# A change to a kernel

A Trainium2 kernel in Tile. Each change is traced through the code before it is run; then its result is given, and at the end why.

## The inputs

From the reference program:

~~~python
D_MODEL = 1024
BATCH = 1
SEQ = 512
DEPTH = 2
GRID_W = 64
CHUNK = 128
EPS = 1e-6
MIX_WIDTH = D_MODEL
RET_HEADS = 8
RET_DH = (MIX_WIDTH // 2) // RET_HEADS
RET_WIDTH = RET_HEADS * RET_DH
ROPE_BASE = 10000.0
NA_HEADS = 8
NA_DH = (MIX_WIDTH // 2) // NA_HEADS
NA_WIDTH = NA_HEADS * NA_DH
NA_WIN_R = 8
NA_WIN_C = 16
NA_QBLK = 16
AB_IN_DIM = 4 * RET_WIDTH + 3 * NA_WIDTH
SSD_INNER = 2 * D_MODEL
SSD_HEADDIM = 64
SSD_HEADS = SSD_INNER // SSD_HEADDIM
SSD_GROUPS = 4
SSD_HPG = SSD_HEADS // SSD_GROUPS
SSD_STATE = 128
SSD_CONV = 5
SSD_XBC = SSD_INNER + 2 * SSD_GROUPS * SSD_STATE
SSD_IN_DIM = SSD_INNER + SSD_XBC + 2 * SSD_HEADS
FFN_DIM = 2816
FFN_CONV = 3
N_EVEN = (DEPTH + 1) // 2
N_ODD = DEPTH // 2
CHUNK_2 = 64
N_MIXERS = 4
N_A = len(range(0, DEPTH, N_MIXERS))
N_B = len(range(1, DEPTH, N_MIXERS))
N_C = len(range(2, DEPTH, N_MIXERS))
N_D = len(range(3, DEPTH, N_MIXERS))
Q_BLOCK = 128
MLA_HEADS = 16
MLA_NOPE = 64
MLA_ROPE = 32
MLA_V = 64
def setup_inputs(seed=0):
    out = dict(first_inputs(seed))
    for name, value in second_inputs(seed + 1).items():
        if name != "x":
            out[name + "_2"] = value
    return out
def setup_inputs(seed=0):
    import zlib
    import numpy as np
    out = dict(_drawn_inputs(seed))
    spreads = {}
    factors = {'c_conv_b': 2.952,
     'norm_mix_2': 6.07,
     'norm_ffn_2': 3.682,
     'mla_q_norm_2': 8.0,
     'mla_kv_norm_2': 8.0,
     'mla_q_gain_2': 8.0,
     'mla_k_gain_2': 8.0,
     'mlstm_head_norm_2': 8.0}
    for name, (base, spread) in spreads.items():
        noise = np.random.default_rng([zlib.crc32(name.encode()), seed]).standard_normal(out[name].shape)
        drawn = base * np.exp(spread * noise) if base else spread * noise
        out[name] = __import__('jax').numpy.asarray(drawn.astype(out[name].dtype))
    for name, factor in factors.items():
        out[name] = (out[name] * factor).astype(out[name].dtype)
    return out
~~~

## The kernel

This version passes the check below. Parts that the changes do not touch are left out, as marked.

~~~python
from collections import deque
from contextlib import ExitStack
from itertools import islice
import numpy as np
import concourse.bacc as bacc
import concourse.bass as bass
import concourse.tile as tile
from concourse import mybir
from concourse.bass_utils import run_bass_kernel_spmd
F32 = mybir.dt.float32
F32R = mybir.dt.float32r
BF16 = mybir.dt.bfloat16
I32 = mybir.dt.int32
AF = mybir.ActivationFunctionType
ALU = mybir.AluOpType
AX = mybir.AxisListType
PSUM = bass.MemoryType.PSUM
DRAM = bass.MemoryType.DRAM
P = 128
S = 512
D = 1024
KB = D // P
FF = 2816
FB = FF // P
MF = 4096
NEG = -1.0e30
EPS = 1e-6
SLOT = 516
NSLOT = 78
WU = 10
def _layout(items):
    at, off = {}, 0
    for name, width in items:
        at[name] = (off, off + width)
        off += width
    return at, off
PRM_ITEMS = (
# ... lines 38 to 42 left out
PRM, NPRM = _layout(PRM_ITEMS)
CST_ITEMS = [("id", 128), ("up", 128), ("low", 128), ("lowi", 128), ("mup", 128), ("mlow", 128), ("mmla", 128),
             ("hind", 2), ("sel4", 16), ("m01", 2), ("cos2", 64), ("sin2", 64), ("nsin2", 64)]
CST, NCST = _layout(CST_ITEMS)
# ... lines 47 to 52 left out
    def put(name, v):
        a, b = CST[name]
        cst[:, a:b] = v
# ... lines 56 to 95 left out
def _cols(v):
    return np.asarray(v).reshape(-1, P).T
def _packT(w, cols=None):
    w = np.asarray(w)
    if cols is not None:
        w = w[:, cols]
    k, n = w.shape
    return w.reshape(k // P, P, n // P, P).transpose(2, 1, 0, 3).reshape(n // P, P, k)
def _packN(w, ncols, kper):
    w = np.asarray(w)
    k, n = w.shape
    v = w.reshape(k // (P * kper), kper, P, n // ncols, ncols).transpose(3, 0, 2, 1, 4)
    return v.reshape(n // ncols, k // (P * kper), P, kper * ncols)
def pack(i):
# ... lines 110 to 153 left out
    a["w_if"] = _packT(i["mlstm_w_if_2"][0], np.tile(np.arange(8), 16))
    a["w_o3"] = _packT(i["mlstm_w_o_2"][0])
    prm = np.zeros((P, NPRM), np.float32)
    def put(name, v):
        s, e = PRM[name]
        prm[:, s:e] = v
    gs = [i["norm_mix_pre"][0], i["norm_mix_post"][0], i["norm_ffn_pre"][0], i["norm_ffn_post"][0],
          i["norm_mix_pre"][1], i["norm_mix_post"][1], i["norm_ffn_pre"][1], i["norm_ffn_post"][1],
          i["norm_mix_2"][0], i["norm_ffn_2"][0], i["norm_mix_2"][1], i["norm_ffn_2"][1]]
    for n, g in enumerate(gs):
        put(f"g{n}", _cols(g))
    for l in range(2):
# ... lines 166 to 172 left out
    put("dtb", np.tile(i["c_dt_bias"][0].reshape(64), 2)[:, None])
# ... lines 174 to 176 left out
    put("bif", np.tile(i["mlstm_b_if_2"][0], 16)[:, None])
    put("lg", i["ab_ret_decay_logit"][0].reshape(1, 16))
    put("alog", i["c_a_log"][0].reshape(1, 64))
    for n in "qk":
        g = i[f"mla_{n}_gain_2"][0]
        put(n + "gain", g[None, 64:])
        put(n + "gc", np.concatenate([g[:64], np.ones(64, np.float32)])[:, None])
    a["prm"] = prm
    return {k: np.ascontiguousarray(v) for k, v in a.items()}
def weave(main, fill, ratio=1.0, rest=True):
    tm = tf = 0.0
    live = True
    for c in main:
        tm += c
        while live and tf < tm * ratio:
            try:
                tf += next(fill)
            except StopIteration:
                live = False
        yield c
    if live and rest:
        yield from fill
def chain(*gens):
    for g in gens:
        yield from g
def drain(*gens):
    for g in gens:
        for _ in g:
            pass
class Post:
    def __init__(self, net, st, g, xd, tag, tail, steps):
        self.net, self.st, self.g, self.xd, self.tag = net, st, g, xd, tag
        self.tail, self.steps = tail, steps
        self.x = []
        self.at = [0, 0]
        self.rb = [None, None]
    def stats(self, hf):
        tbs = range(2 * hf, 2 * hf + 2)
        self.rc = self.net.rcol(self.st["sq"], D, f"{self.tag}{hf}", tbs)
    def rows(self, hf):
        self.rb[hf] = self.net.bcast(self.rc, range(2 * hf, 2 * hf + 2))
    def apply(self, hf, upto):
        n = self.net
        hs = slice(hf * S // 2, (hf + 1) * S // 2)
        for k in range(self.at[hf], upto):
            m, x = self.st["m"][k][:, hs], self.x[k][:, hs]
            n.nc.vector.scalar_tensor_tensor(out=m, in0=m, scalar=n.p(self.g)[:, k:k + 1], in1=self.rb[hf][:, hs],
                                             op0=ALU.mult, op1=ALU.mult)
            n.nc.vector.tensor_add(x, x, m)
            if k == KB - 1:
                n.brel(self.rb[hf])
            if hf:
                n.rel(self.st["m"][k])
        self.at[hf] = max(upto, self.at[hf])
    def finish(self, firsts):
        n = self.net
        self.x.extend(n.reload(self.xd))
        drain(self.tail(0))
        W = []
        for i, _ in enumerate(self.tail(1)):
            if i % self.steps[2] == 0 and len(W) < len(firsts):
                W.append(n.wload_s(firsts[len(W)]))
            if i == self.steps[0]:
                self.stats(0)
# ... lines 241 to 244 left out
    def ready(self, hf, k):
        if hf == 0:
            self.apply(0, min(k + 2, KB))
            if k == 2:
                self.stats(1)
                self.net.rel(self.st["sq"])
            if k == 5:
                self.rows(1)
            if k == KB - 1:
                self.apply(1, 1)
        else:
            self.apply(1, min(k + 2, KB))
class Net:
    def __init__(self, ctx, tc, a):
        self.tc, self.nc, self.a = tc, tc.nc, a
        nc = self.nc
        def pool(name, bufs, **k):
            return ctx.enter_context(tc.tile_pool(name=name, bufs=bufs, **k))
# ... lines 263 to 273 left out
        self.prm = self.cp.tile([P, NPRM], F32, name="prm")
        self.cst = self.cp.tile([P, NCST], F32, name="cst")
        self.ones = self.cp.tile([P, P], F32, name="ones")
        self.idb = self.cp.tile([P, P], BF16, name="idb")
        self.mlab = self.cp.tile([P, P], BF16, name="mlab")
        self.mupb = self.cp.tile([P, P], BF16, name="mupb")
        self.mlowb = self.cp.tile([P, P], BF16, name="mlowb")
        self.sel = self.cp.tile([P, 64], F32R, name="sel")
        self.sel4 = self.cp.tile([P, 16], F32R, name="sel4")
    def consts(self):
        nc = self.nc
        nc.sync.dma_start(out=self.cst, in_=self.a["cst"])
        nc.sync.dma_start(out=self.prm[:, 96:], in_=self.a["prm"][:, 96:])
        nc.vector.tensor_copy(self.idb, self.c("id"))
        nc.vector.tensor_copy(self.mlab, self.c("mmla"))
        nc.vector.tensor_copy(self.mupb, self.c("mup"))
        nc.vector.tensor_copy(self.mlowb, self.c("mlow"))
        nc.vector.tensor_copy(self.sel4, self.c("sel4"))
        nc.vector.tensor_add(self.sel, self.c("id")[:, 0:64], self.c("id")[:, 64:128])
    def p(self, name):
        s, e = PRM[name]
        return self.prm[:, s:e]
    def c(self, name):
        s, e = CST[name]
        return self.cst[:, s:e]
    def T(self, *shape, dt=F32):
        shape = shape or (S,)
        i = self.slots.popleft()
        self.low = min(self.low, len(self.slots))
        self.n += 1
        full = self.sp.tile([P, SLOT], dt, tag=f"S{i}", name=f"v{self.n}")
        w = int(np.prod(shape))
        t = full[:, :w]
        if len(shape) == 2:
            t = t.rearrange("p (a b) -> p a b", b=shape[1])
        elif len(shape) == 3:
            t = t.rearrange("p (a b c) -> p a b c", b=shape[1], c=shape[2])
        self.own[id(t)] = (i, t)
        return t
    def R(self, *shape):
        return self.T(*shape, dt=F32R)
    def rel(self, *ts):
        for t in ts:
            if isinstance(t, (list, tuple)):
                self.rel(*t)
            else:
                self.slots.append(self.own.pop(id(t))[0])
    def bank(self):
        i = self.banks.popleft()
        self.n += 1
        t = self.pp.tile([P, S], F32, tag=f"B{i}", name=f"b{self.n}")
        self.own[id(t)] = (i, t)
        return t
    def brel(self, *ts):
        for t in ts:
            self.banks.append(self.own.pop(id(t))[0])
    def sm(self, tag, *shape, bufs=None):
        w = int(np.prod(shape))
        t = self.mp.tile([P, w], F32, tag=tag, name=f"{tag}_{self.n}", bufs=bufs)
        self.n += 1
        if len(shape) == 2:
            t = t.rearrange("p (a b) -> p a b", b=shape[1])
        elif len(shape) == 3:
            t = t.rearrange("p (a b c) -> p a b c", b=shape[1], c=shape[2])
        return t
    def split(self, src, scale=None):
        hi, lo = self.R(), self.R()
        self.split_to(hi, lo, src, scale)
        return hi, lo
    def split_to(self, hi, lo, src, scale=None):
        nc = self.nc
        if scale is None:
            nc.scalar.activation(hi, src, AF.Copy)
            nc.vector.tensor_sub(lo, src, hi.bitcast(F32))
        else:
            nc.scalar.activation(hi, src, AF.Copy, scale=scale)
            nc.vector.scalar_tensor_tensor(out=lo, in0=src, scalar=scale, in1=hi.bitcast(F32),
                                           op0=ALU.mult, op1=ALU.subtract)
    def sub(self, out, x, y):
        self.nc.vector.tensor_sub(out, x, y)
    def pool_add(self, out, x, y):
        self.nc.gpsimd.tensor_add(out, x, y)
    def wload(self, src, dma_lo=False):
        nc = self.nc
        w = src.shape[-1]
        self.n += 1
        raw = self.wp.tile([P, 1024], F32, tag="raw", name=f"wr{self.n}")[:, :w]
        hi = self.wp.tile([P, 1024], F32R, tag="whi", name=f"wh{self.n}")[:, :w]
        lo = self.wp.tile([P, 1024], F32R, tag="wlo", name=f"wl{self.n}")[:, :w]
        nc.sync.dma_start(out=raw, in_=src)
        if dma_lo:
            nc.scalar.activation(lo, raw, AF.Copy, scale=-1.0)
            nc.gpsimd.dma_start(out=lo, in_=src, accum_op=ALU.add)
            nc.scalar.activation(hi, raw, AF.Copy)
# ... lines 368 to 371 left out
    def mm3(self, ps, lh, ll, rh, rl, start, stop):
        mm = self.nc.tensor.matmul
        mm(ps, lh, rh, start=start, stop=False)
        mm(ps, lh, rl, start=False, stop=False)
        mm(ps, ll, rh, start=False, stop=stop)
    def wload_s(self, src):
        w = src.shape[-1]
        self.n += 1
        raw = self.wp.tile([P, 1024], F32, tag="raw", name=f"wr{self.n}")[:, :w]
        self.nc.sync.dma_start(out=raw, in_=src)
        return [self.split(raw[:, j:j + S]) for j in range(0, w, S)]
    def gemm_T(self, w, n0, n1, kb, X, evac, dma_lo=False):
        xh, xl = X
        for n in range(n0, n1):
# ... lines 386 to 400 left out
            yield 0.648 * kn
    def gemm_N(self, w, kper, nc_, kb, X, evac, before=None, keep=False):
        xh, xl = X
        ps = [self.bank() for _ in range(4)]
        for ch in range(kb // kper):
            wh, wl = self.wload(w[ch])
            for kk in range(kper):
                k = ch * kper + kk
                if before:
                    before(k)
                s = slice(kk * nc_, (kk + 1) * nc_)
                for tb in range(4):
                    t = slice(tb * P, (tb + 1) * P)
                    self.mm3(ps[tb][:, :nc_], xh[k][:, t], xl[k][:, t], wh[:, s], wl[:, s], k == 0, k == kb - 1)
            if ch == kb // kper - 1:
                evac(ps)
                if not keep:
                    self.brel(*ps)
            yield 2.592 * kper
    def colsum(self, sqs, rhs=None, tbs=range(4)):
        b = self.bank()
        rhs = self.ones[:, 0:2] if rhs is None else rhs
        v = b[:, 0:8].rearrange("p (a b) -> p a b", b=2)
        for n, sq in enumerate(sqs):
            for tb in tbs:
                self.nc.tensor.matmul(v[:, tb, :], sq[:, tb * P:(tb + 1) * P], rhs,
                                      start=n == 0 and tb == tbs[0], stop=n == len(sqs) - 1 and tb == tbs[-1])
        return b, v
    def rsqrt(self, out, src, scale):
        nc = self.nc
        shape = list(out.shape)[1:]
        w = int(np.prod(shape))
        v, t = self.sm(f"nv{w}", *shape, bufs=2), self.sm(f"nt{w}", *shape, bufs=2)
        nc.vector.tensor_scalar(out=v, in0=src, scalar1=scale, scalar2=EPS, op0=ALU.mult, op1=ALU.add)
        nc.vector.tensor_scalar(out=t.bitcast(I32), in0=v.bitcast(I32), scalar1=1, scalar2=None,
                                op0=ALU.logical_shift_right)
        nc.vector.tensor_scalar(out=out.bitcast(I32), in0=t.bitcast(I32), scalar1=-1, scalar2=0x5F3759DF,
                                op0=ALU.mult, op1=ALU.add)
        for _ in range(3):
            nc.vector.tensor_mul(t, out, out)
            nc.vector.scalar_tensor_tensor(out=t, in0=t, scalar=-0.5, in1=v, op0=ALU.mult, op1=ALU.mult)
            nc.vector.scalar_tensor_tensor(out=out, in0=t, scalar=1.5, in1=out, op0=ALU.add, op1=ALU.mult)
    def rcol(self, sqs, dim, tag, tbs=range(4)):
        b, v = self.colsum(sqs, None, tbs)
        r = self.sm(tag, 4, bufs=1)
        s = slice(tbs[0], tbs[-1] + 1)
        self.rsqrt(r[:, s], v[:, s, 0], 1.0 / dim)
        self.brel(b)
        return r
    def bcast(self, col, tbs=range(4)):
        b = self.bank()
        for tb in tbs:
            self.nc.tensor.transpose(b[:, tb * P:(tb + 1) * P], col[:, tb:tb + 1].to_broadcast([P, P]), self.c("id"))
        return b
    def bcast_sb(self, col):
        b = self.bcast(col)
        t = self.T()
        self.nc.scalar.activation(t, b, AF.Copy)
        self.brel(b)
        return t
    def softplus(self, out, v, w):
        nc = self.nc
        t = [self.T(w) for _ in range(4)]
        u, s, s2, q = t
        nc.vector.scalar_tensor_tensor(out=u, in0=v, scalar=-1.0, in1=v, op0=ALU.mult, op1=ALU.min)
        nc.scalar.activation(u, u, AF.Exp)
        nc.vector.tensor_scalar_add(s, u, 2.0)
        nc.vector.reciprocal(s, s)
        nc.vector.tensor_mul(s, s, u)
        nc.vector.tensor_mul(s2, s, s)
        nc.vector.tensor_scalar_mul(q, s2, 1.0 / 17)
        for k in (15, 13, 11, 9, 7, 5, 3):
            nc.vector.scalar_tensor_tensor(out=q, in0=q, scalar=1.0 / k, in1=s2, op0=ALU.add, op1=ALU.mult)
        nc.vector.scalar_tensor_tensor(out=q, in0=q, scalar=1.0, in1=s, op0=ALU.add, op1=ALU.mult)
        nc.vector.tensor_scalar(out=s, in0=v, scalar1=0.0, scalar2=0.5, op0=ALU.max, op1=ALU.mult)
        nc.vector.tensor_add(q, q, s)
        nc.vector.tensor_scalar_mul(out, q, 2.0)
        self.rel(t)
    def enter(self, xs, g, tag, firsts, more, at=(3, 1)):
        X, sqs = ([], []), []
        ps = [self.bank() for _ in firsts]
        if isinstance(xs, list):
            x, halves = xs, [slice(0, S)]
            W = [self.wload_s(w) for w in firsts]
            ready = None
        else:
            x, halves = xs.x, [slice(0, S // 2), slice(S // 2, S)]
            W = xs.finish(firsts)
            ready = xs.ready
        for n, hs in enumerate(halves):
            for k in range(KB):
                if ready:
                    ready(n, k)
                if n == 0:
                    X[0].append(self.R())
                    X[1].append(self.R())
                h, l = X[0][k][:, hs], X[1][k][:, hs]
                self.split_to(h, l, x[k][:, hs], self.p(g)[:, k:k + 1])
                for w, b in zip(W, ps):
                    wh, wl = w[k // 4]
                    s = slice(k % 4 * P, (k % 4 + 1) * P)
                    self.mm3(b[:, hs], wh[:, s], wl[:, s], h, l, k == 0, k == KB - 1)
                self.square(sqs, x[k][:, hs], k, hs)
        self.rel(W)
        for n, w in enumerate(more):
            b = self.bank()
            wh, wl = self.wload(w)
            for k in range(KB):
                s = slice(k * P, (k + 1) * P)
                self.mm3(b, wh[:, s], wl[:, s], X[0][k], X[1][k], k == 0, k == KB - 1)
                if n == 0 and k == at[0]:
                    rc = self.rcol(sqs, D, tag)
                    self.rel(sqs)
                if n == 1 and k == at[1]:
                    rb = self.bcast_sb(rc)
            ps.append(b)
        return x, X, rc, rb, ps
    def square(self, sqs, src, n, hs=slice(0, S)):
        if n == 0:
            if not sqs:
                sqs.append(self.T())
            self.nc.scalar.activation(sqs[0][:, hs], src, AF.Square)
        else:
            sq = self.T()
            self.nc.scalar.activation(sq[:, hs], src, AF.Square)
            self.pool_add(sqs[0][:, hs], sq[:, hs], sqs[0][:, hs])
            self.rel(sq)
    def flush(self, ps, evac):
        for n, b in enumerate(ps):
            evac(n, b)
            self.brel(b)
    def spill(self, x, name):
        d = self.dp.tile([KB, P, S], F32, name=name)
        for k in range(KB):
            self.nc.sync.dma_start(out=d[k], in_=x[k])
        self.rel(x)
        return d
    def reload(self, xd):
        x = []
        for k in range(KB):
            t = self.T()
            self.nc.sync.dma_start(out=t, in_=xd[k])
            x.append(t)
        return x
    def evac_m(self, st):
        def f(n, ps, hs=slice(0, S)):
            self.square(st["sq"], ps[:, hs], n, hs)
            if len(st["m"]) <= n:
                st["m"].append(self.T())
            self.nc.vector.tensor_copy(st["m"][n][:, hs], ps[:, hs])
        return f
    def gemm_tail(self, w, n0, n1, kb, X, evac):
        W = {}
# ... lines 554 to 570 left out
        return run
    def first_rows(self, x, xd, g, X, sqs):
        def f(k):
            for n in range(2) if k == 0 else range(k + 1, min(k + 2, KB)):
                self.nc.sync.dma_start(out=x[n], in_=xd[n])
            h, l = self.split(x[k], self.p(g)[:, k:k + 1])
            X[0].append(h)
            X[1].append(l)
            self.square(sqs, x[k], k)
        return f
    def mixer0(self, x, xd):
        nc = self.nc
        LR, LN, M0, M1, M2 = 2, 2, 0.7, 1.4, 0.8
        X, sqs = ([], []), []
        cs0, ramp, ramp2 = self.T(NCS0), self.T(), self.T(256)
        held = []
# ... lines 587 to 596 left out
        rc = self.rcol(sqs, D, "rc0")
        self.rel(sqs, x)
        rb = self.bcast_sb(rc)
# ... lines 600 to 613 left out
        for tb in range(4):
# ... lines 615 to 661 left out
        O = [None] * 8
# ... lines 663 to 695 left out
        def decays(h):
            E, e2 = self.T(4, P), self.T(2, P)
            nc.scalar.activation(E[:, 2], ramp2[:, 0:P], AF.Exp, scale=lg[:, 8 + h:9 + h])
            nc.scalar.activation(E[:, 1], ramp2[:, P:], AF.Exp, scale=lg[:, h:h + 1])
            nc.scalar.activation(e2[:, 0, :], cs0[:, 256:384], AF.Exp, scale=lg[:, h:h + 1])
            nc.scalar.activation(e2[:, 1, :], cs0[:, 384:512], AF.Exp, scale=lg[:, 8 + h:9 + h])
            for j in (0, 3):
                nc.gpsimd.tensor_mul(E[:, j], e2[:, 0, :], e2[:, 1, :])
            self.rel(e2)
            tabs[h] = E
# ... lines 706 to 747 left out
        def gn_stats(p):
            sq, ys = gn[p]
            b, v = self.colsum([sq], self.c("hind"))
            self.rel(sq)
            rs = self.sm("grs", 4, 2)
            self.rsqrt(rs, v, 1.0 / 64)
            self.brel(b)
            re = self.T(4, 2, 64)
            nc.vector.tensor_copy(re.rearrange("p a b c -> p (a b) c"),
                                  rs.rearrange("p a b -> p (a b)").unsqueeze(2).to_broadcast([P, 8, 64]))
            gn[p] = re, ys
        def gn_apply(p):
            re, ys = gn[p]
            b = self.bank()
            for tb in range(4):
                nc.tensor.transpose(b[:, tb * P:(tb + 1) * P], re[:, tb].rearrange("p a b -> p (a b)"), self.c("id"))
            t = self.T()
            nc.vector.scalar_tensor_tensor(out=t, in0=ys, scalar=self.p("gn")[:, p:p + 1], in1=b,
                                           op0=ALU.mult, op1=ALU.mult)
            self.brel(b)
            self.rel(re, ys)
            O[p] = t
# ... lines 770 to 789 left out
        rg = [None] * 4
        def rgev(n, ps):
            t = self.T()
            nc.vector.tensor_mul(t, ps, rb)
            s = self.T()
            nc.scalar.activation(s, t, AF.Silu)
            nc.vector.tensor_mul(s, s, O[n])
            self.rel(t, O[n])
            O[n] = self.split(s)
            self.rel(s)
# ... lines 800 to 827 left out
                        nc.tensor.transpose(b[:, j * P:(j + 1) * P], src[:, j * P:(j + 1) * P], self.c("id"))
# ... lines 829 to 861 left out
        def na_turn(p, hf, hh):
            e = ss.pop((p, hf, hh))
            b = self.bank()
            for j in range(4):
                nc.tensor.transpose(b[:, j * P:(j + 1) * P],
                                    e.rearrange("p a b -> p (a b)")[:, j * P:(j + 1) * P], self.c("id"))
            self.rel(e)
            pt = self.T(4, P)
            nc.scalar.activation(pt.rearrange("p a b -> p (a b)"), b, AF.Copy)
            self.brel(b)
            pts[p, hf, hh] = pt
# ... lines 873 to 896 left out
        def neighbours():
            unit = [(p, hf, hh) for p in range(4) for hf in range(2) for hh in range(2)]
            for u in range(16 + LN + 1):
                if u < 16:
                    na_score(*unit[u])
                if 0 <= u - LN < 16:
                    na_turn(*unit[u - LN])
                if u - LN >= 1:
                    na_value(*unit[u - LN - 1])
                yield 2.6
        def nag(p):
            yield from self.gemm_T(self.a["w_na"], 3 * p, 3 * p + 3, KB, X, naev)
# ... lines 909 to 918 left out
        st = {"m": [], "sq": []}
# ... lines 920 to 923 left out
    def ffn(self, x, l):
        nc = self.nc
        wu = self.a[f"w_up{l}"]
        x, X, rc, rb, ps = self.enter(x, f"g{4 * l + 2}", f"rcf{l}", [wu[0], wu[1], wu[2], wu[3]], [wu[4], wu[5]])
# ... lines 928 to 930 left out
        H = ([], [])
# ... lines 932 to 953 left out
        st = {"m": [], "sq": []}
# ... lines 955 to 957 left out
    def ssd(self, x):
# ... lines 959 to 961 left out
        x, X, rc, rb, ps = self.enter(x, "g4", "rc1", [self.a["w_dt"][0], wz[0], wz[1]],
                                  [wz[2], wz[3]])
# ... lines 964 to 975 left out
                nc.tensor.transpose(b[:, tb * P:(tb + 1) * P], t[:, tb * P:(tb + 1) * P], self.c("id"))
# ... lines 977 to 1014 left out
                nc.tensor.transpose(b[:, c * P:(c + 1) * P], c2[:, c], self.c("id"))
# ... lines 1016 to 1042 left out
        Z = {}
        def zev(n, ps):
            t = self.T()
            nc.vector.tensor_mul(t, ps, rb)
            Z[n] = t
            if n % 2:
                for k in (n - 1, n):
                    nc.scalar.activation(Z[k], Z[k], AF.Silu)
        def fourT(src):
            b = self.bank()
            for c in range(4):
                nc.tensor.transpose(b[:, c * P:(c + 1) * P], src(c), self.c("id"))
            return b
        Y = {}
        def scan(g):
# ... lines 1058 to 1067 left out
            B = self.T()
            nc.scalar.activation(B, b, AF.Copy)
            self.brel(b)
            C = self.split(cT)
# ... lines 1072 to 1081 left out
            def nb(name, c, d):
                h0 = 32 * d + 8 * g
                return nat[name][:, c, h0:h0 + 8].unsqueeze(2).to_broadcast([P, 8, 64])
            chunk = ([0, 1, 2], [3, 2, 1])
            xs, hs, H = {}, {}, [None, None]
            def weigh(d, n):
                c = chunk[d][n]
                t = self.T(8, 64)
                nc.vector.tensor_mul(t, xn[c], nb("tw", c, d))
                xs[d, n] = t
# ... lines 1092 to 1128 left out
            W = {}
            def decay(i0):
# ... lines 1131 to 1143 left out
                for i, h in zip((i0, i0 + 1), hs):
# ... lines 1145 to 1156 left out
                    W[i] = t[1]
            sqs = []
            def intra(pr):
                b = self.bank()
                for c in range(4):
                    nc.tensor.matmul(b[:, c * P:(c + 1) * P],
                                     inter[c].rearrange("p a b -> p (a b)")[:, pr * P:(pr + 1) * P], self.c("id"),
                                     start=c == 0, stop=False, is_transpose=True)
                for c in range(4):
                    for hh in range(2):
                        nc.tensor.matmul(b[64 * hh:64 * hh + 64, c * P:(c + 1) * P], xn[c][:, 2 * pr + hh, :],
                                         W[2 * pr + hh][:, c], start=False, stop=c == 3)
                self.rel(W.pop(2 * pr), W.pop(2 * pr + 1))
                n = 4 * g + pr
                y, y2, sq = self.T(), self.T(), self.T()
                nc.vector.scalar_tensor_tensor(out=y, in0=xT[pr], scalar=self.p("dskip")[:, n:n + 1],
                                               in1=b, op0=ALU.mult, op1=ALU.add)
# ... lines 1174 to 1176 left out
                self.rel(y, Z[n])
                nc.scalar.activation(sq, y2, AF.Square)
                Y[g, pr] = y2
                if pr:
                    self.pool_add(sqs[0], sqs[0], sq)
                    self.rel(sq)
                else:
                    sqs.append(sq)
            weigh(0, 0)
            weigh(1, 0)
# ... lines 1187 to 1197 left out
            yield 2.0
            carry(0, 2)
            carry(1, 2)
            self.rel(C)
            yield 2.0
            yield 3.0
            for i in range(8):
                if i % 2 == 0 and i + 2 < 8:
                    decay(i + 2)
                yield 1.5
                if i % 2:
                    intra(i // 2)
                yield 2.5
            self.rel(cb, xn, inter)
            yield 3.0
            rg = self.rcol(sqs, 512, f"rg{g}")
            self.rel(sqs)
            yield 4.0
            rb = self.bcast(rg)
            for pr in range(4):
                y2 = Y[g, pr]
                nc.vector.tensor_mul(y2, y2, rb)
                if pr == 3:
                    self.brel(rb)
                Y[g, pr] = self.split(y2, self.p("cng")[:, 4 * g + pr:4 * g + pr + 1])
                self.rel(y2)
            yield 1.0
        m = [None] * 8
        st = {"m": [], "sq": []}
        full = slice(0, S)
        def omm(gs, n, W, hs):
            ps = self.bank()
            for i, g in enumerate(gs):
                wh, wl = W[i]
                for k in range(4):
                    s = slice((4 * (n % 2) + k) * P, (4 * (n % 2) + k + 1) * P)
                    self.mm3(ps[:, hs], wh[:, s], wl[:, s], Y[g, k][0][:, hs], Y[g, k][1][:, hs],
                             i == 0 and k == 0, i == len(gs) - 1 and k == 3)
            if m[n] is None:
                m[n] = self.T()
                nc.scalar.activation(m[n], ps, AF.Copy)
            else:
                nc.vector.tensor_add(m[n][:, hs], m[n][:, hs], ps[:, hs])
            self.brel(ps)
            if gs[-1] == 3:
                self.square(st["sq"], m[n][:, hs], n, hs)
        def oproj(gs, n1=KB):
            for n in range(n1):
                if n % 2 == 0:
                    W = [self.wload(self.a["w_co"][g, n // 2]) for g in gs]
                omm(gs, n, W, full)
                yield 2.6 * len(gs)
            if n1 == KB:
                orel(gs)
        def orel(gs):
            for g in gs:
                for k in range(4):
                    self.rel(Y[g, k])
        W = {}
        def tail(hf):
            for n in range(2, KB):
                if hf == 0 and n % 2 == 0:
                    W[n // 2] = [self.wload(self.a["w_co"][3, n // 2])]
                omm([3], n, W[n // 2], slice(hf * S // 2, (hf + 1) * S // 2))
                if hf and n == KB - 1:
                    orel([3])
                yield 1.3
        def xbc(g):
            yield from self.gemm_T(self.a["w_xbc"], 6 * g, 6 * g + 6, KB, X, xev, True)
        def zg(g, a=0, b=4):
            yield from self.gemm_T(self.a["w_z"], 4 * g + a, 4 * g + b, KB, X, zev, True)
        dts = dtev(ps[0])
        next(dts)
        self.flush(ps[1:], zev)
        fill = chain(xbc(0), xbc(1), zg(1, 0, Z1))
        drain(weave(dts, fill, 1.0, False))
        drain(weave(scan(0), fill, R0))
        drain(weave(scan(1), chain(zg(1, Z1, 4), xbc(2), oproj([0])), R1))
# ... lines 1276 to 1279 left out
        self.rel(list(nat.values()), hl)
        st["m"] = m
        return Post(self, st, "g5", xd, "rp1", tail, (1, 4, 1))
    def resid(self, x):
        def f(n, ps):
            t = self.T()
            self.nc.vector.tensor_add(t, x[n], ps)
            self.rel(x[n])
            x[n] = t
        return f
    def mla(self, x):
        nc = self.nc
        LT, LV, T1, TQ, U0, UE = 7, 9, 3, 13, 48, 2
        wk = self.a["w_dkv"]
        x, X, rc, rb, ps = self.enter(x, "g8", "rc2", [wk[0], wk[1], wk[2]],
                                  [self.a["w_dq"][0], self.a["w_dq"][1]])
        xd = self.spill(x, "xm")
        sq = {"q": [], "kv": []}
        cq, ckv = ([], []), ([], [])
        kr = self.T(4, 32)
        ssr = self.sm("ssr", 4, bufs=1)
        def lat(nm, dst, gain):
            def f(n, ps):
                t = self.T()
                nc.scalar.activation(t, ps, AF.Square)
                if sq[nm]:
                    self.pool_add(sq[nm][0], sq[nm][0], t)
                    self.rel(t)
                else:
                    sq[nm].append(t)
                h, l = self.split(ps, self.p(gain)[:, n:n + 1])
                dst[0].append(h)
                dst[1].append(l)
# ... lines 1313 to 1316 left out
        def krev(n, ps):
# ... lines 1318 to 1320 left out
            for tb in range(4):
                nc.tensor.transpose(b[:, tb * P:(tb + 1) * P], t[:, tb * P:(tb + 1) * P], self.c("id"))
            self.rel(t)
            u, w, v = self.T(4, 32), self.T(4, 32), self.T(4, 32)
# ... lines 1325 to 1327 left out
            nc.vector.tensor_reduce(out=ssr, in_=w, op=ALU.add, axis=AX.X)
            nc.vector.tensor_mul(u, u, kg.unsqueeze(1).to_broadcast([P, 4, 32]))
            nc.vector.tensor_mul(w[:, :, 0:16], u[:, :, 0:16], cos)
            nc.vector.tensor_mul(w[:, :, 16:32], u[:, :, 16:32], cos)
# ... lines 1332 to 1335 left out
            self.rel(u, v, w)
        rq, rkv = self.sm("rcq", 4, bufs=1), self.sm("rckv", 4, bufs=1)
        rq2, rkv2 = self.sm("rcq2", 4, bufs=1), self.sm("rckv2", 4, bufs=1)
        latkv = lat("kv", ckv, "kvn")
        latq = lat("q", cq, "qn")
        self.flush(ps, lambda n, b: latkv(n, b) if n < 2 else krev(n, b) if n == 2 else latq(n - 3, b))
        drain(self.gemm_T(self.a["w_dq"], 2, 3, KB, X, latq))
        r2 = self.sm("rc2s", 4, bufs=1)
        nc.vector.tensor_mul(r2, rc, rc)
        for nm, r, rr, dim in (("kv", rkv, rkv2, 256), ("q", rq, rq2, 384)):
            b, v = self.colsum(sq[nm])
            self.rel(sq[nm])
            nc.vector.tensor_mul(r, v[:, :, 0], r2)
            self.brel(b)
            self.rsqrt(r, r, 1.0 / dim)
            nc.vector.tensor_mul(r, r, rc)
            nc.vector.tensor_mul(rr, r, r)
        self.rel(X, rb)
        qg = self.p("qgain")
        tabs = self.T(4, 4, 16)
        for n, (t, g) in enumerate(((cos, 0), (cos, 1), (self.c("nsin2").rearrange("p (t c) -> p t c", c=16), 1), (sin, 0))):
            nc.gpsimd.tensor_mul(tabs[:, :, n], t, qg[:, 16 * g:16 * g + 16].unsqueeze(1).to_broadcast([P, 4, 16]))
        Q = {}
        def nat(w, nc_, kb, C):
            W = [self.wload(w[:, k * nc_:min(kb, k + 2) * nc_]) for k in range(0, kb, 2)]
            for tb in range(4):
                ps = self.bank()
                t = slice(tb * P, (tb + 1) * P)
                for k in range(kb):
                    wh, wl = W[k // 2]
                    s = slice(k % 2 * nc_, (k % 2 + 1) * nc_)
                    self.mm3(ps[:, :nc_], C[0][k][:, t], C[1][k][:, t], wh[:, s], wl[:, s], k == 0, k == kb - 1)
                yield tb, ps
                self.brel(ps)
# ... lines 1370 to 1419 left out
        O = ([], [])
# ... lines 1421 to 1427 left out
                    nc.tensor.transpose(b[:96, tb * P:(tb + 1) * P], Q[qd, nm][tb][:, hh, :], self.c("id"))
# ... lines 1429 to 1438 left out
        def score(h, qb):
            (qh, ql), (kh, kl), Pn = hd[h]
            N = max((qb + 1) * P, 256)
# ... lines 1442 to 1460 left out
        def turn(h, kb):
            Pn = hd[h][2]
            b = self.bank()
            for qb in range(kb, 4):
                nc.tensor.transpose(b[:, qb * P:(qb + 1) * P], Pn[qb][:, kb * P:(kb + 1) * P], self.c("id"))
            t = self.T()
            nc.scalar.activation(t[:, kb * P:], b[:, kb * P:], AF.Copy)
            self.brel(b)
            pt[h, kb] = t
            if kb == 3:
                self.rel(Pn)
# ... lines 1472 to 1488 left out
        def out(half):
            for n in range(KB):
                ps = self.bank()
                if n % 2 == 0:
                    wh, wl = self.wload(self.a["w_o2"][half, n // 2])
                for k in range(4):
                    s = slice((4 * (n % 2) + k) * P, (4 * (n % 2) + k + 1) * P)
                    self.mm3(ps, wh[:, s], wl[:, s], O[0][4 * half + k], O[1][4 * half + k], k == 0, k == 3)
                self.resid(x)(n, ps)
                self.brel(ps)
                yield 2.6
        def take(gen, n):
            for _ in range(n):
                next(gen, None)
# ... lines 1503 to 1532 left out
    def mlp(self, x, l, out=None):
        nc = self.nc
        w1 = self.a[f"w_f1{l}"]
        x, X, rc, rb, ps = self.enter(x, f"g{9 + 2 * l}", f"rcm{l}", [w1[0], w1[1], w1[2]], [w1[3], w1[4]])
        nc.vector.tensor_mul(rb, rb, rb)
        for hf in range(2):
            H = ([], [])
            def ev(n, ps):
                t, h = self.T(), self.T()
                nc.scalar.activation(t, ps, AF.Relu)
                nc.vector.tensor_mul(h, t, t)
                hi, lo = self.split(h)
                H[0].append(hi)
                H[1].append(lo)
                self.rel(t, h)
            def ev2(n, ps, hs=slice(0, S)):
                t = self.T()
                nc.vector.tensor_mul(t[:, hs], ps[:, hs], rb[:, hs])
                nc.vector.tensor_add(x[n][:, hs], x[n][:, hs], t[:, hs])
                self.rel(t)
                if hf and out is not None:
                    nc.sync.dma_start(out=out[n][:, hs], in_=x[n][:, hs])
            if hf == 0:
                self.flush(ps, ev)
            drain(self.gemm_T(w1, 16 if hf else 5, 16 * hf + 16, KB, X, ev))
            if hf:
                self.rel(X)
            w2 = self.a[f"w_f2{l}"][:, :, 2048 * hf:2048 * (hf + 1)]
            if hf and out is not None:
                drain(self.gemm_T(w2, 0, KB - 1, 16, H, ev2))
                tail = self.gemm_tail(w2, KB - 1, KB, 16, H, ev2)
                drain(tail(0), tail(1))
            else:
                drain(self.gemm_T(w2, 0, KB, 16, H, ev2))
                self.rel(H)
        self.rel(rb)
        return x
    def mlstm(self, x):
        nc = self.nc
        H0, H1, H2, H3, NP, HY = 0.8, 1.2, 0.8, 0.8, 4, 8.0
        wq = self.a["w_mqk"]
        x, X, rc, rb, ps = self.enter(x, "g10", "rc3", [self.a["w_if"][0], wq[0], wq[1]], [wq[2], wq[3]])
        gn = {n: self.sm("gt" + n, 4, 4, bufs=1) for n in ("a", "em")}
        hl = self.R()
        def ifev(ps):
            t = self.T()
            nc.vector.tensor_mul(t, ps, rb)
            self.brel(ps)
            b15 = self.sm("b15", 1, bufs=1)
            nc.vector.tensor_scalar_mul(b15, self.p("bif"), 1.0 / 15)
            nc.scalar.activation(t, t, AF.Tanh, scale=1.0 / 15, bias=b15)
            yield 3.0
            b = self.bank()
            for tb in range(4):
                nc.tensor.transpose(b[:, tb * P:(tb + 1) * P], t[:, tb * P:(tb + 1) * P], self.c("id"))
            self.rel(t)
            bv = b.rearrange("p (t h) -> p t h", h=P)
            li, nf, lf = self.sm("mli", 4, 4, bufs=1), self.sm("mnf", 16, bufs=1), self.sm("mlf", 16, bufs=1)
            nc.vector.tensor_scalar_mul(li, bv[:, :, 0:4], 15.0)
            nc.vector.tensor_scalar_mul(nf.rearrange("p (t h) -> p t h", h=4), bv[:, :, 4:8], -15.0)
            self.brel(b)
            self.softplus(lf, nf, 16)
            lfv = lf.rearrange("p (t h) -> p t h", h=4)
            yield 6.0
            b = self.bank()
            cs = b[:, 0:16].rearrange("p (t h) -> p t h", h=4)
            for c in range(4):
                for c1 in range(c + 1):
                    nc.tensor.matmul(cs[:, c, :], self.c("up") if c1 == c else self.ones, lfv[:, c1, :],
                                     start=c1 == 0, stop=c1 == c)
            nb = self.sm("mnb", 4, 4, bufs=1)
            nc.vector.tensor_copy(nb, cs)
            self.brel(b)
            nc.vector.tensor_add(gn["a"], li, nb)
            rep = self.T(4, 32, 4)
            nc.vector.tensor_copy(rep, gn["a"].unsqueeze(2).to_broadcast([P, 4, 32, 4]))
            yield 1.0
            b = self.bank()
            for c in range(4):
                nc.tensor.transpose(b[:, c * P:(c + 1) * P], rep[:, c].rearrange("p a b -> p (a b)"), self.c("id"))
            self.rel(rep)
            at, M = self.T(), self.T()
            nc.vector.tensor_copy(at, b)
            self.brel(b)
            nc.vector.tensor_tensor_scan(out=M, data0=at, data1=at, initial=0.0, op0=ALU.max, op1=ALU.max)
            self.rel(at)
            nc.scalar.activation(hl, M, AF.Copy)
            nc.vector.tensor_sub(hl[64:128, :], M[64:128, :], hl[64:128, :].bitcast(F32))
            yield 3.0
            b = self.bank()
            for c in range(4):
                nc.tensor.transpose(b[:, c * P:(c + 1) * P], M[:, c * P:(c + 1) * P], self.c("id"))
            self.rel(M)
            nc.vector.tensor_sub(gn["em"], nb, b.rearrange("p (t h) -> p t h", h=P)[:, :, 0:4])
            self.brel(b)
            nc.scalar.activation(gn["em"], gn["em"], AF.Exp)
        qk = {}
        def qkev(n, ps):
            t = self.T()
            nc.vector.tensor_mul(t, ps, rb)
            qk[n] = self.split(t)
            self.rel(t)
        V = {}
        def mvev(cg):
            def f(ps):
                for tb in range(4):
                    hi, lo = self.R(2, 258), self.R(2, 258)
                    src = ps[tb].rearrange("p (a b) -> p a b", b=256)
                    r = rc[:, tb:tb + 1]
                    nc.gpsimd.memset(hi[:, :, 256:258].bitcast(F32), 1.0)
                    nc.gpsimd.memset(lo[:, :, 256:258].bitcast(F32), 0.0)
                    nc.scalar.activation(hi[:, :, 0:256], src, AF.Copy, scale=r)
                    nc.vector.scalar_tensor_tensor(out=lo[:, :, 0:256], in0=src, scalar=r,
                                                   in1=hi[:, :, 0:256].bitcast(F32), op0=ALU.mult, op1=ALU.subtract)
                    V[tb, cg] = (hi, lo)
            return f
        G = {}
        def oev(n, ps):
            t = self.T()
            nc.vector.tensor_mul(t, ps, rb)
            nc.scalar.activation(t, t, AF.Sigmoid)
            G[n] = t
        O = ([], [])
        def head(h):
# ... lines 1657 to 1659 left out
            M = self.T()
# ... lines 1661 to 1665 left out
            W = []
# ... lines 1667 to 1715 left out
                    nc.tensor.transpose(b[:, tb * P:(tb + 1) * P], fin[tb][:, j * P:(j + 1) * P], self.c("id"))
# ... lines 1717 to 1729 left out
        def qkg(h):
            return self.gemm_T(self.a["w_mqk"], 2 * h, 2 * h + 2, KB, X, qkev)
        def og(h):
            return self.gemm_T(self.a["w_mo"], 2 * h, 2 * h + 2, KB, X, oev)
        def vg(c):
            return self.gemm_N(self.a["w_mv"][c], 2, 512, KB, X, mvev(c))
        wo = self.a["w_o3"]
        part = []
        def wo_part(n1):
            for n in range(n1):
                ps = self.bank()
                wh, wl = self.wload(wo[n][:, 0:6 * P])
                for k in range(6):
                    s = slice(k * P, (k + 1) * P)
                    self.mm3(ps, wh[:, s], wl[:, s], O[0][k], O[1][k], k == 0, False)
                part.append(ps)
                yield 3.9
# ... lines 1747 to 1756 left out
        for n, ps in enumerate(part):
# ... lines 1758 to 1780 left out
def kernel(**inputs):
    arrays = pack(inputs)
    nc = bacc.Bacc("TRN2", target_bir_lowering=False, num_devices=1)
    aps = {n: nc.dram_tensor("in_" + n, v.shape, mybir.dt.from_np(v.dtype), kind="ExternalInput").ap()
           for n, v in arrays.items()}
    aps["outT"] = nc.dram_tensor("outT", (KB, P, S), F32, kind="ExternalOutput").ap()
    with tile.TileContext(nc) as tc:
        build(tc, aps)
    r = run_bass_kernel_spmd(nc, [{"in_" + n: v for n, v in arrays.items()}], core_ids=[0])
    return np.ascontiguousarray(r.results[0]["outT"].reshape(D, S).T)[None]
~~~

## The check

Each version is built for the chip and then run in the instruction-level simulator with its race detector on. The run must end, and the outputs must be finite and agree with the reference within bounds. A version can fail by a data race, a semaphore race, a deadlock, NaN or inf, wrong values, a read of memory that it has not written, or a refusal by the build. The simulator fills memory that was never written with NaN and refuses most reads of bytes that still belong to an earlier tile. Tile gives a tile its slot at its first write; tiles of one tag take their slots in the order in which the code first writes them, while other ready work may be reordered; a deadlock over slots is found when the kernel is built. The race detector takes semaphore waits and drains, with what follows from them, as order. Queue order serves between TensorE's matmuls and transposes, except in the row-tile case below; on another engine it does not order a compute instruction's write after an earlier compute instruction's read, whatever the distance. It also counts as data races, when nothing orders them, two engines on one PSUM bank and 32-partition quadrant, reads included; two matmuls from different row tiles of one tiling mode into one bank and quadrant; and two Pool instructions in which different Q7 cores both read or both write the same 16 partitions, the cores being counted from each operand's start partition. A wait on an engine's compute instruction covers its earlier compute instructions. Most reads of SBUF or PSUM bytes last written under another tensor's name are refused, padding included.

## Change 1, to the kernel above

~~~diff
--- before.py
+++ after.py
@@ -212,9 +212,9 @@
         self.rb = [None, None]
     def stats(self, hf):
         tbs = range(2 * hf, 2 * hf + 2)
-        self.rc = self.net.rcol(self.st["sq"], D, f"{self.tag}{hf}", tbs)
+        self.rc = self.net.rrow(self.st["sq"], D, tbs)
     def rows(self, hf):
-        self.rb[hf] = self.net.bcast(self.rc, range(2 * hf, 2 * hf + 2))
+        self.rb[hf] = self.net.brow(self.rc, range(2 * hf, 2 * hf + 2))
     def apply(self, hf, upto):
         n = self.net
         hs = slice(hf * S // 2, (hf + 1) * S // 2)
@@ -427,10 +427,11 @@
                                       start=n == 0 and tb == tbs[0], stop=n == len(sqs) - 1 and tb == tbs[-1])
         return b, v
     def rsqrt(self, out, src, scale):
-        nc = self.nc
         shape = list(out.shape)[1:]
         w = int(np.prod(shape))
-        v, t = self.sm(f"nv{w}", *shape, bufs=2), self.sm(f"nt{w}", *shape, bufs=2)
+        self.newton(out, src, scale, self.sm(f"nv{w}", *shape, bufs=2), self.sm(f"nt{w}", *shape, bufs=2))
+    def newton(self, out, src, scale, v, t):
+        nc = self.nc
         nc.vector.tensor_scalar(out=v, in0=src, scalar1=scale, scalar2=EPS, op0=ALU.mult, op1=ALU.add)
         nc.vector.tensor_scalar(out=t.bitcast(I32), in0=v.bitcast(I32), scalar1=1, scalar2=None,
                                 op0=ALU.logical_shift_right)
@@ -447,13 +448,31 @@
         self.rsqrt(r[:, s], v[:, s, 0], 1.0 / dim)
         self.brel(b)
         return r
+    def rrow(self, sqs, dim, tbs=range(4)):
+        b, t = self.bank(), self.T(4, P)
+        for n, sq in enumerate(sqs):
+            for tb in tbs:
+                self.nc.tensor.matmul(b[32 * tb:32 * tb + 32, 0:P], self.ones[:, 0:32], sq[:, tb * P:(tb + 1) * P],
+                                      start=n == 0, stop=n == len(sqs) - 1)
+        s = slice(32 * tbs[0], 32 * tbs[-1] + 32)
+        self.newton(t[s, 0], b[s, 0:P], 1.0 / dim, t[s, 1], t[s, 2])
+        self.brel(b)
+        return t
+    def brow(self, t, tbs=range(4)):
+        b = self.bank()
+        for tb in tbs:
+            s = slice(32 * tb, 32 * tb + 32)
+            self.nc.tensor.matmul(b[:, tb * P:(tb + 1) * P], self.c("id")[s, 32 * tb:32 * tb + 1].to_broadcast([32, P]),
+                                  t[s, 0], start=True, stop=True)
+        self.rel(t)
+        return b
     def bcast(self, col, tbs=range(4)):
         b = self.bank()
         for tb in tbs:
             self.nc.tensor.transpose(b[:, tb * P:(tb + 1) * P], col[:, tb:tb + 1].to_broadcast([P, P]), self.c("id"))
         return b
-    def bcast_sb(self, col):
-        b = self.bcast(col)
+    def bcast_sb(self, col, how=None):
+        b = (how or self.bcast)(col)
         t = self.T()
         self.nc.scalar.activation(t, b, AF.Copy)
         self.brel(b)
@@ -476,7 +495,7 @@
         nc.vector.tensor_add(q, q, s)
         nc.vector.tensor_scalar_mul(out, q, 2.0)
         self.rel(t)
-    def enter(self, xs, g, tag, firsts, more, at=(3, 1)):
+    def enter(self, xs, g, tag, firsts, more, at=(3, 1), col=False):
         X, sqs = ([], []), []
         ps = [self.bank() for _ in firsts]
         if isinstance(xs, list):
@@ -509,10 +528,10 @@
                 s = slice(k * P, (k + 1) * P)
                 self.mm3(b, wh[:, s], wl[:, s], X[0][k], X[1][k], k == 0, k == KB - 1)
                 if n == 0 and k == at[0]:
-                    rc = self.rcol(sqs, D, tag)
+                    rc = self.rcol(sqs, D, tag) if col else self.rrow(sqs, D)
                     self.rel(sqs)
                 if n == 1 and k == at[1]:
-                    rb = self.bcast_sb(rc)
+                    rb = self.bcast_sb(rc) if col else self.bcast_sb(rc, self.brow)
             ps.append(b)
         return x, X, rc, rb, ps
     def square(self, sqs, src, n, hs=slice(0, S)):
@@ -1210,10 +1229,10 @@
                 yield 2.5
             self.rel(cb, xn, inter)
             yield 3.0
-            rg = self.rcol(sqs, 512, f"rg{g}")
+            rg = self.rrow(sqs, 512)
             self.rel(sqs)
             yield 4.0
-            rb = self.bcast(rg)
+            rb = self.brow(rg)
             for pr in range(4):
                 y2 = Y[g, pr]
                 nc.vector.tensor_mul(y2, y2, rb)
@@ -1292,7 +1311,7 @@
         LT, LV, T1, TQ, U0, UE = 7, 9, 3, 13, 48, 2
         wk = self.a["w_dkv"]
         x, X, rc, rb, ps = self.enter(x, "g8", "rc2", [wk[0], wk[1], wk[2]],
-                                  [self.a["w_dq"][0], self.a["w_dq"][1]])
+                                  [self.a["w_dq"][0], self.a["w_dq"][1]], col=True)
         xd = self.spill(x, "xm")
         sq = {"q": [], "kv": []}
         cq, ckv = ([], []), ([], [])
@@ -1571,7 +1590,7 @@
         nc = self.nc
         H0, H1, H2, H3, NP, HY = 0.8, 1.2, 0.8, 0.8, 4, 8.0
         wq = self.a["w_mqk"]
-        x, X, rc, rb, ps = self.enter(x, "g10", "rc3", [self.a["w_if"][0], wq[0], wq[1]], [wq[2], wq[3]])
+        x, X, rc, rb, ps = self.enter(x, "g10", "rc3", [self.a["w_if"][0], wq[0], wq[1]], [wq[2], wq[3]], col=True)
         gn = {n: self.sm("gt" + n, 4, 4, bufs=1) for n in ("a", "em")}
         hl = self.R()
         def ifev(ps):
~~~

### Trace

1. The diff, hunk by hunk.
- `Post.stats` and `Post.rows`: `rcol` becomes `rrow`, `bcast` becomes `brow`; `self.rc` is now a slot tile, `self.rb[hf]` still a PSUM bank.
- `rsqrt`: the body moves into `newton(out, src, scale, v, t)`; tags `nv{w}`, `nt{w}` unchanged.
- New `rrow`: one bank `B{i}`, one slot `T(4, P)`; matmuls into `b[32*tb:32*tb+32, 0:P]`; `newton` on partitions `s`. New `brow`: one bank, matmuls with K=32 operands starting at partition `32*tb`.
- `bcast_sb` gains `how`.
- `enter` gains `col=False`.
- `enter` body: `rrow` and `brow` are the default, `rcol` and `bcast` only with `col`.
- `scan` in `ssd`: `rg` from `rrow`, `rb` from `brow`.
- `mla` and `mlstm` pass `col=True`.

2. The `rsqrt` split. The same instructions run on the same two `sm` tiles for `gn_stats`, `rcol` and the `mla` loop. `mla` needs `rc` as a [P, 4] column in `nc.vector.tensor_mul(r2, rc, rc)`, and `mlstm` in `r = rc[:, tb:tb + 1]`; both pass `col=True`, which keeps them as they were. `mixer0` calls `rcol` directly and `self.bcast_sb(rc)` with `how=None`, so it takes `bcast`.

3. The matmuls of `rrow`. The stationary operand `self.ones[:, 0:32]` is K=128, M=32; the moving operand `sq[:, tb*P:(tb+1)*P]` is K=128, N=128, both float32. The output is partitions 0-31, 32-63, 64-95, 96-127 for tb=0..3, columns 0:128, 512 bytes of the bank. Both operands start at partition 0, so all four matmuls share the row position and differ in the column tile. Is this the conflict the check names? It names different row tiles; these are column tiles on different quadrants, and queue order serves.

4. Flags in `rrow`. Can `start=n == 0` on tb=1 clear the bits of tb=0? A start clears the bank on the quadrants that the matmul writes, and each tb owns one quadrant. `square` appends only `if not sqs`, and `intra` appends only at `pr == 0`, so `sqs` has one entry and every matmul has start and stop set. Each partition of quadrant tb receives, in column j, the sum of squares of token `tb*128 + j`.

5. `newton` inside `rrow`. For `tbs=range(4)`, `s` is 0:128; for `stats(0)` it is 0:64; for `stats(1)` it is 64:128. The source `b[s, 0:P]` is exactly what step 3 wrote. `v = t[s, 1]` is written first, `t[s, 2]` from it, `t[s, 0]` from that; `t[s, 3]` is never touched. VectorE reads PSUM once, with one PSUM input. The two-input instructions take both inputs from the same start partition. No unwritten byte is read.

6. Values of `brow`. The stationary operand is `id[s, 32*tb:32*tb+1]` broadcast to [32, 128]: local row 0 is 1, the other 31 rows are 0. So `out[m, j] = t[32*tb, 0, j]` for all 128 partitions m, the scale of token `tb*128 + j`. `t[s, 0]` is finite on all 32 rows by step 5. For `rows(1)`, tb=2,3 read partitions 64-127 and write columns 256:512, which `self.rb[hf][:, hs]` reads. `start=True` clears bits only and nothing accumulates. The arithmetic agrees with `bcast`.

7. Tile positions in `brow`. The Trainium skill, "TensorE: Matmul & The Clock Gate", states that the row position follows the partition where both operands start, at 0, 32, 64 or 96, and that small-K matmuls in distinct row groups run concurrently. The loop by hand:
- tb=0: operands at partitions 0-31, row tile 0, output partitions 0-127, columns 0:128.
- tb=1: partitions 32-63, row tile 1, output partitions 0-127, columns 128:256.
- tb=2: row tile 2, columns 256:384.
- tb=3: partitions 96-127, row tile 3, columns 384:512.
All have K=32, M=128, one tiling mode. `b = self.bank()` is taken once, a [128, 512] float32 tile of 2048 bytes a partition, one bank. Each output covers all four quadrants of that bank.

8. Does anything order tb=0 and tb=1? They follow each other in the TensorE queue with no instruction between them. Both read `t` and `cst` and write disjoint columns of one tile; `t` is complete after the last `newton` instruction, so one wait before tb=0 releases all four. Two TensorE instructions get only queue order from Tile, and the check excepts row tiles from queue order. The Trainium skill, "PSUM — Partial Sum Buffer", states that different row tiles cannot access one bank at the same time, that software has to synchronise them, and that disjoint columns of a bank and quadrant still collide. The removed `bcast` transposes had operands of all 128 partitions, `col[:, tb:tb + 1].to_broadcast([P, P])`, so they were never on different row tiles. The new pair is a data race by the detector's own rule, on every schedule.

9. Where it is first met. `mixer0` keeps `bcast` for its entry norm. The first `enter` with a `Post` calls `xs.finish(firsts)`, and `ready(0, 5)` calls `self.rows(1)`, with row tiles 2 and 3 into one bank; `apply(0, ...)` needs `rb[0]`, filled by `rows(0)` with row tiles 0 and 1. The printed `enter` line then runs `self.bcast_sb(rc, self.brow)` with four row tiles, and `scan` repeats it for each g.

10. Slots and releases. `rrow` holds one more slot until `brow` runs `self.rel(t)`; 78 slots exist, and the total in use cannot be formed from the printed lines. Each `rrow` takes one bank and returns it by `self.brel(b)`, as `rcol` did. Is `self.rc` overwritten before release? `stats(1)` comes at k=2 of half 0, after `apply(0, 3)` at k=1 has used `rb[0]`, so `rows(0)` has released the first tile. `enter` returns a released `rc` to `ffn`, `ssd` and `mlp`; the printed part of `mlp` never uses it.

11. The end of `finish` and the bodies of `ffn` and of the start of `ssd` are left out, so a later use of `rc` there cannot be examined.

12. Legality at build. The broadcast stationary operand has a zero step along the free dimension and dim 0 steps one row; its start partition equals that of `t[s, 0]`, and starts of 0, 32, 64, 96 are the allowed ones. Whether a float32 matmul with a zero-step stationary operand or at position 96 is refused, the Trainium skill does not say; it remains a possible refusal without support in the printed lines.

13. Weighing. The values, the flags and the written ranges close in steps 2 to 6. A refusal by the build would come earlier but is only possible. The row-tile conflict of steps 7 and 8 is certain on every schedule and arises at the first `brow` call, where two K=32 matmuls from different row tiles write one bank on all four quadrants. The forecast is a data race reported as a PSUM bank conflict.

Verdict before the run: it fails with a data race (chance of passing: 5 in 100).

### Result

The version failed with a data race.

~~~text
PsumBankConflict: PSUM bank conflict (core 0): PE WRITE(b591_3034) and the earlier PE WRITE(b591_3034) both use PSUM bank 3, partitions 0-31, and nothing orders them: the earlier instruction is PE instruction #1490 and engine PE is only synchronized with PE instructions through #1468. PSUM collision: two Tensor Engine matmuls from different row tiles (stationary operands at SBUF partitions 0 and 32, tiling mode 32x128) write the same PSUM bank quadrant (partitions 0-127 and 0-127) without ordering. The PE array runs different row tiles of one tiling mode concurrently; on trn2 this is NRT error 1004 (PSUM_COLLISION) at 4 or more fp32 columns per matmul and silently wrong sums at 1-2 columns.
Prior Instruction I-3035 :  PE Matmult wait:S[DVE_49]>=409 out=[dt.float32@b591_3034_set:[[512, 128], [1, 128]]] in=[dt.float32@v581_2966_set:[[516, 32], [1, 128]], dt.float32@cst_73_set:[[1108, 32], [0, 128]]] start_tensor_calc=True stop_tensor_calc=True tile_size=(32, 128) tile_position=(0, 0) 
Current Instruction I-3036 :  PE Matmult out=[dt.float32@b591_3034_set+128:[[512, 128], [1, 128]]] in=[dt.float32@v581_2966_set+16512:[[516, 32], [1, 128]], dt.float32@cst_73_set+35488:[[1108, 32], [0, 128]]] start_tensor_calc=True stop_tensor_calc=True tile_size=(32, 128) tile_position=(32, 0)  update:S[PE_49]+=23
~~~

## Trying a fix

Steps 7 and 8 found this. The write at tile_position=(32, 0) follows the one at (0, 0) into b591_3034, both tile_size=(32, 128), PE synchronized only through #1468. A repair must give all matmuls of one `brow` call the same row tile, without reading unwritten halves of `t`.

~~~diff
--- before.py
+++ after.py
@@ -461,8 +461,8 @@
     def brow(self, t, tbs=range(4)):
         b = self.bank()
+        s = slice(32 * tbs[0], 32 * tbs[-1] + 32)
         for tb in tbs:
-            s = slice(32 * tb, 32 * tb + 32)
-            self.nc.tensor.matmul(b[:, tb * P:(tb + 1) * P], self.c("id")[s, 32 * tb:32 * tb + 1].to_broadcast([32, P]),
-                                  t[s, 0], start=True, stop=True)
+            col = self.c("id")[s, 32 * tb:32 * tb + 1].to_broadcast([32 * len(tbs), P])
+            self.nc.tensor.matmul(b[:, tb * P:(tb + 1) * P], col, t[s, 0], start=True, stop=True)
         self.rel(t)
         return b
~~~

Each call now has one row tile: K=128 at partition 0 for four blocks, K=64 at 0 or 64 for a half. The identity column selects row 32*tb; `newton` wrote every row read, so the other products are zero times finite. The two halves use separate banks, and slot and bank counts do not change. What remains is a use of the released `rc` in left-out lines, or a later fault that the stopped run hid; both look unlikely. Chance of passing: 86 in 100.

The patched version passed the check.

The run confirms that `brow` with one row tile per call passes with `rrow` kept, and that any later use of `rc` does no harm there; the patched version was not run on a chip. The patch cures the fault and gives up only the 32-partition operands of `brow`, with their concurrent row tiles. "A repair must give" is too strong: a bank for each row tile, or a wait between the matmuls, would also serve.

## Why change 1 failed

The deciding rule, in the message and in the Trainium skill, "PSUM — Partial Sum Buffer": TensorE writes from different row tiles of one tiling mode into one bank and quadrant need an order that the queue does not give. That page reports error 1004 from 4 fp32 columns per matmul, and these write 128, so a chip would be harmed; this was not run on one. Before the change, the `bcast` transposes spanned all 128 partitions, so queue order served.

The trace in hindsight. The forecast was right. Steps 7 and 8 decided it and hold: they name the row tile of each `tb`, the one bank and the missing order between tb=0 and tb=1. The first run already settles the doubt of step 12, since the program was built with the zero-step stationary operand and the slices at partition 96. It also settles the slot total left open in step 10. The call of `rows(0)` in step 9 rests on left-out lines of `finish`. The race stopped the first run before the outputs could be compared. The patched version completes the run, which bears out the single-row selection of step 6 and shows that no later use of `rc`, left open in step 11, breaks the result. No second fault showed.

To carry over. When a change slices matmul operands by partition, so that they span 32 or 64 partitions from different starts, list each matmul's row tile, bank and quadrants: matmuls from different row tiles of one tiling mode into one bank and quadrant, with nothing but the queue to order them, can collide even on disjoint columns.
